# A change to a kernel

A Trainium2 kernel in raw Bass. Each change is traced through the code before it is run; then its result is given, and at the end why.

## The inputs

From the reference program:

~~~python
D_MODEL = 1024
BATCH = 1
SEQ = 512
DEPTH = 2
DEC_BATCH = 8
DEC_SEQ = 8
PAST_LEN = 4096
PAGE_SIZE = 128
N_MIXERS = 2
N_A_LAYERS = (DEPTH + 1) // 2
N_B_LAYERS = DEPTH // 2
HEAD_SIZE = 64
RWKV_HEADS = D_MODEL // HEAD_SIZE
DECAY_LORA = 64
AAA_LORA = 64
GATE_LORA = 128
GN_EPS = 6.4e-4
CONV_WIDTH = 31
LN_EPS = 1e-5
N_KEYS = 128
N_EXPERTS = N_KEYS * N_KEYS
PEER_HEADS = 8
PEER_TOPK = 16
PEER_DQ = 256
PEER_DK_HALF = PEER_DQ // 2
PEER_BLOCK = 128
RMS_EPS = 1e-6
kernel_name = "rwkv7_conformerconv_peer_hybrid_step"
_drawn_inputs = setup_inputs
def setup_inputs(seed: int = 0) -> dict:
    key = jax.random.key(seed)
    ks = iter(jax.random.split(key, 64))
    f32 = jnp.float32
    nrm = lambda shape, scale: jax.random.normal(next(ks), shape, f32) * scale
    D, A, Bn = D_MODEL, N_A_LAYERS, N_B_LAYERS
    H, N = RWKV_HEADS, HEAD_SIZE
    return {
        "x_prompt": nrm((BATCH, SEQ, D), 1.0),
        "x_sample": nrm((DEC_BATCH, DEC_SEQ, D), 1.0),
        "state_wkv": nrm((A, DEC_BATCH, H, N, N), 0.5),
        "state_shift": nrm((A, DEC_BATCH, D), 1.0),
        "state_conv": nrm((Bn, DEC_BATCH, CONV_WIDTH - 1, D), 0.5),
        "rwkv_mu": jax.random.uniform(next(ks), (A, 6, D), f32),
        "rwkv_w_rkv": nrm((A, 3, D, D), D ** -0.5),
        "rwkv_w0": nrm((A, D), 0.5) - 1.0,
        "rwkv_w1": nrm((A, D, DECAY_LORA), D ** -0.5),
        "rwkv_w2": nrm((A, DECAY_LORA, D), 0.5 * DECAY_LORA ** -0.5),
        "rwkv_a0": nrm((A, D), 0.1),
        "rwkv_a1": nrm((A, D, AAA_LORA), D ** -0.5),
        "rwkv_a2": nrm((A, AAA_LORA, D), 0.5 * AAA_LORA ** -0.5),
        "rwkv_g1": nrm((A, D, GATE_LORA), D ** -0.5),
        "rwkv_g2": nrm((A, GATE_LORA, D), GATE_LORA ** -0.5),
        "rwkv_k_k": 0.85 + nrm((A, D), 0.05),
        "rwkv_k_a": 1.0 + nrm((A, D), 0.05),
        "rwkv_r_k": nrm((A, H, N), 0.1),
        "rwkv_ln_w": 1.0 + nrm((A, D), 0.05),
        "rwkv_ln_b": nrm((A, D), 0.01),
        "rwkv_w_o": nrm((A, D, D), D ** -0.5),
        "conv_w_pw1": nrm((Bn, D, 2 * D), D ** -0.5),
        "conv_b_pw1": nrm((Bn, 2 * D), 0.01),
        "conv_w_dw": nrm((Bn, CONV_WIDTH, D), CONV_WIDTH ** -0.5),
        "conv_b_dw": nrm((Bn, D), 0.01),
        "conv_ln_g": 1.0 + nrm((Bn, D), 0.05),
        "conv_ln_b": nrm((Bn, D), 0.01),
        "conv_w_pw2": nrm((Bn, D, D), D ** -0.5),
        "conv_b_pw2": nrm((Bn, D), 0.01),
        "norm_mix": 1.0 + nrm((DEPTH, D), 0.05),
        "norm_ffn": 1.0 + nrm((DEPTH, D), 0.05),
        "peer_w_q": nrm((DEPTH, D, PEER_HEADS * PEER_DQ), D ** -0.5),
        "peer_sub_keys": nrm((DEPTH, PEER_HEADS, 2, N_KEYS, PEER_DK_HALF), PEER_DK_HALF ** -0.5),
        "peer_u": nrm((DEPTH, N_EXPERTS, D), D ** -0.5),
        "peer_v": nrm((DEPTH, N_EXPERTS, D), PEER_HEADS ** -0.5),
        "norm_final": 1.0 + nrm((D,), 0.05),
    }
def setup_inputs(seed=0):
    import zlib
    import numpy as np
    out = dict(_drawn_inputs(seed))
    spreads = {}
    factors = {'rwkv_ln_b': 2.774,
     'conv_b_pw1': 4.516,
     'conv_b_dw': 3.308,
     'conv_ln_b': 4.989,
     'conv_b_pw2': 3.636}
    for name, (base, spread) in spreads.items():
        noise = np.random.default_rng([zlib.crc32(name.encode()), seed]).standard_normal(out[name].shape)
        drawn = base * np.exp(spread * noise) if base else spread * noise
        out[name] = __import__('jax').numpy.asarray(drawn.astype(out[name].dtype))
    for name, factor in factors.items():
        out[name] = (out[name] * factor).astype(out[name].dtype)
    return out
~~~

## The kernel

This version passes the check below. Parts that the changes do not touch are left out, as marked.

~~~python
import concourse.bass as bass
from concourse import mybir
from contextlib import ExitStack
import numpy as np
F32 = mybir.dt.float32
U32 = mybir.dt.uint32
ALU = mybir.AluOpType
ACT = mybir.ActivationFunctionType
AX = mybir.AxisListType
P = 128
D = 1024
C = D // P
T = 512
SB, ST = 8, 8
NS = SB * ST
N = T + NS
HALF = N // 2
NB = T // P
HD = 64
TAPS = 31
PAST = TAPS - 1
HEADS, TOPK, NKEYS = 8, 16, 128
# ... lines 23 to 29 left out
 NMIX0, NMIX1, NFFN0, NFFN1, NFIN, TAP0) = (0, 6, 7, 8, 9, 10, 11, 12, 13, 14, 15, 16, 17, 18,
                                            19, 20, 21, 22, 23, 24)
NPAR = TAP0 + TAPS
class Steps:
    def __init__(self, sem, names, start=0, a_pass_ahead=False):
        self.sem, self.names, self.next = sem, list(names), 0
        self.start = len(self.names) if a_pass_ahead else start
    def value(self, name, i=0):
        return i * len(self.names) + (self.start + self.names.index(name) + 1)
# ... lines 39 to 46 left out
    def at(self, name):
        assert self.names[self.next] == name, (name, self.names[self.next])
        self.next = (self.next + 1) % len(self.names)
        return self.sem
class Region:
    def __init__(self, tensor, at=0):
        self.tensor, self.at = tensor, at
# ... lines 54 to 71 left out
def rmsnorm(nc, K, gain, out, store=None, ahead=()):
    n = K.name()
    act_s = Steps(K.sem(f"{n}_act"), [f"square{c}" for c in range(C)] + ["root"])
# ... lines 75 to 78 left out
    root, inv = K.small[:, 2 * N:3 * N], K.small[:, 3 * N:4 * N]
    with nc.Block() as block:
        @block.scalar
        def _(act):
# ... lines 83 to 87 left out
            act.activation(halves(root), of_banks(K.ps, 0), ACT.Sqrt,
                                      bias=K.eps[:, 0:1], scale=1.0 / D).then_inc(act_s.at("root"), 1)
# ... lines 90 to 99 left out
            dve.wait_ge(act_s.sem, act_s.value("root"))
# ... lines 101 to 190 left out
def wkv(nc, K, I, xm, y_out, hid_wa, hid_g, R, wo_loaded, x_back):
# ... lines 192 to 196 left out
    at, rt, bt, kt = (factors[:, j, :] for j in range(4))
# ... lines 198 to 267 left out
    ps = K.ps
# ... lines 269 to 282 left out
    with nc.Block() as block:
        @block.sync
        def _(sp):
# ... lines 286 to 297 left out
            for j, m in enumerate(weight):
                sp.dma_start(K.w[j], I["w_rkv"][m]).then_inc(wl[j], 16)
            sp.wait_ge(zeroed, 1)
            load_state(0)
            for i in range(C):
                if i < C - 1:
                    for j, name in enumerate(("k1", "r1", "v1")):
                        sp.wait_ge(pe_s.sem, pe_s.value(f"{name}.{i}"))
                        sp.dma_start(K.w[j], I["w_rkv"][3 * (i + 1) + weight[j]]).then_inc(wl[j], 16)
                    sp.wait_ge(act_s.sem, act_s.value(f"k1.{i}"))
                    sp.wait_ge(dve_s.sem, dve_s.value(f"rk.{i}"))
                    sp.dma_start(prm, I["cpar"][i + 1]).then_inc(prm_loaded, 16)
                    sp.wait_ge(pe_s.sem, pe_s.value(f"g.{i}"))
                    sp.dma_start(low2, I["low2"][i + 1]).then_inc(low_loaded, 16)
                else:
                    for j, name in enumerate(("k1", "r1")):
                        sp.wait_ge(pe_s.sem, pe_s.value(f"{name}.{i}"))
                        sp.dma_start(K.w[j], I["w_o"][j]).then_inc(wo_loaded[j], 16)
# ... lines 316 to 320 left out
                for e in range(2):
                    q = of_head(e)
                    sp.dma_start(I["o_wkv_p"][i, q], state[q, q]).then_inc(p_stored, 16)
            sp.wait_ge(dve_s.sem, dve_s.value(f"y.{C - 1}"))
            sp.dma_start(K.x[:, X_EARLY:C, :], I["x"][:, X_EARLY:C, :]).then_inc(x_back, 16)
            store_s_state(C - 1)
            sp.dma_start(K.x[:, 0:X_EARLY, :], I["x"][:, 0:X_EARLY, :]).then_inc(x_back, 16)
# ... lines 328 to 587 left out
        def _(act):
            def decay_and_rate(n, h):
                act.wait_ge(pe_s.sem, pe_s.value(f"wa{h}.{n}"))
                act.activation(sg[:, of_half(h)], ps[:, 2, 0:HALF], ACT.Sigmoid, bias=prm[:, W0:W0 + 1]).then_inc(act_s.at(f"w{h}.{n}"), 1)
                act.activation(av[:, of_half(h)], ps[:, 3, 0:HALF], ACT.Sigmoid, bias=prm[:, A0:A0 + 1]).then_inc(act_s.at(f"a{h}.{n}"), 1)
            def key(n, h):
                act.wait_ge(pe_s.sem, pe_s.value(f"k{h}.{n}"))
                act.activation(k_s[:, of_half(h)], ps[:, 2 + h, 0:HALF], ACT.Copy)
                act.activation(sq[:, of_half(h)], ps[:, 2 + h, 0:HALF], ACT.Square, scale=prm[:, K_K:K_K + 1]).then_inc(act_s.at(f"k{h}.{n}"), 1)
# ... lines 597 to 599 left out
            def key_norm(n, h):
                act.wait_ge(pe_s.sem, pe_s.value(f"n{h}.{n}"))
                act.activation(nrm[:, of_half(h)], ps[:, 2 + h, 0:HALF], ACT.Sqrt).then_inc(act_s.at(f"n{h}.{n}"), 1)
            def value(n, h):
                act.wait_ge(pe_s.sem, pe_s.value(f"v{h}.{n}"))
                act.activation(v_s[:, of_half(h)], ps[:, 2 + h, 0:HALF], ACT.Copy).then_inc(act_s.at(f"v{h}.{n}"), 1)
            def exps(n, part):
# ... lines 607 to 611 left out
                if part == 2:
                    act.activation(e_prev, lprev, ACT.Exp, scale=-KAPPA)
                    act.activation(esc[:, n % 2], sc, ACT.Exp, scale=-KAPPA).then_inc(act_s.at(f"exps.{n}"), 1)
# ... lines 615 to 627 left out
            for i in range(C):
# ... lines 629 to 631 left out
                for e, bank in enumerate((6, 7)):
                    act.wait_ge(pe_s.sem, pe_s.value(f"gram_L{e}.{i}"))
                    act.activation(L[:, e], by_block(ps[:, bank, 0:NB * HD]), ACT.Copy)
                    act.activation(L_low[HD:P, e], by_block(ps[HD:P, bank, NB * HD:2 * NB * HD]), ACT.Copy).then_inc(act_s.at(f"gram_L{e}.{i}"), 1)
# ... lines 636 to 696 left out
                act.activation(ysq, yc, ACT.Square).then_inc(act_s.at(f"ysq.{i}"), 1)
                act.wait_ge(pe_s.sem, pe_s.value(f"var.{i}"))
                act.activation(halves(sd), of_banks(ps, 0), ACT.Sqrt, bias=K.eps[:, 1:2], scale=1.0 / HD).then_inc(act_s.at(f"sd.{i}"), 1)
        @block.vector
        def _(dve):
            tt, ts, stt = dve.tensor_tensor, dve.tensor_scalar, dve.scalar_tensor_tensor
            dve.memset(s_state, 0.0).then_inc(zeroed, 1)
            dve.memset(XT, 0.0)
            def logs(n):
# ... lines 706 to 719 left out
                tt(lprev, cum, sg, ALU.subtract).then_inc(dve_s.at(f"logs.{n}"), 1)
            def rated_key(n):
# ... lines 722 to 724 left out
                stt(out=kf, in0=kf, scalar=1.0, in1=k_s, op0=ALU.add, op1=ALU.mult).then_inc(dve_s.at(f"kf.{n}"), 1)
            def reciprocal(view, part):
                at = slice(part * N // 4, (part + 1) * N // 4)
                dve.reciprocal(view[:, at], view[:, at])
# ... lines 729 to 732 left out
            def unit_key(n):
                dve.drain()
                stt(out=kk, in0=k_s, scalar=prm[:, K_K:K_K + 1], in1=nrm, op0=ALU.mult, op1=ALU.mult).then_inc(dve_s.at(f"kk.{n}"), 1)
            def bonus_terms(n):
                dve.wait_ge(act_s.sem, act_s.value(f"r1.{n}"))
                stt(out=rk, in0=r_s, scalar=prm[:, R_K:R_K + 1], in1=kf, op0=ALU.mult, op1=ALU.mult).then_inc(dve_s.at(f"rk.{n}"), 1)
# ... lines 739 to 747 left out
            def new_sample_state(i):
# ... lines 749 to 751 left out
                tt(s_state, s_state, unsq(esc[:, i % 2, 3 * NB:3 * NB + SB], 2, P), ALU.mult).then_inc(dve_s.at(f"s_state.{i}"), 1)
# ... lines 753 to 781 left out
            for i in range(C):
# ... lines 783 to 786 left out
                tt(halves(bon[i % 2]), of_banks(ps, 2), halves(v_s), ALU.mult).then_inc(dve_s.at(f"bonus.{i}"), 1)
                for e in range(2):
                    dve.wait_ge(pe_s.sem, pe_s.value(f"gram_LT{e}.{i}"))
                    tt(XTd[:, e], by_block(ps[:, 4 + e, 0:NB * HD]), unsq(lev(0, 1), 1, NB), ALU.mult).then_inc(dve_s.at(f"maskLT{e}.{i}"), 1)
                dve.drain()
                for e in range(2):
                    tt(XTd[:, e], XTd[:, e], unsq(K.ident2, 1, NB), ALU.add).then_inc(dve_s.at(f"level0_{e}.{i}"), 1)
                banks = {("G", 0): 0, ("G", 1): 1, ("RB", 0): 2, ("RB", 1): 6, ("RK", 0): 3, ("RK", 1): 7}
                for name, dst, mask in (("G", G, K.m_before), ("RB", RB, K.m_upto), ("RK", RK, K.m_upto)):
                    for e in range(2):
                        dve.wait_ge(pe_s.sem, pe_s.value(f"gram_{name}{e}.{i}"))
                        tt(dst[:, e], by_block(ps[:, banks[name, e], :]), unsq(mask, 1, NB), ALU.mult).then_inc(dve_s.at(f"gram{name}{e}.{i}"), 1)
# ... lines 799 to 801 left out
                for l in range(1, LEVELS):
                    for g in range(2):
                        dve.wait_ge(pe_s.sem, pe_s.value(f"dXT{l}_{g}.{i}"))
                        if l < LEVELS - 1:
                            rows = later(XTd[:, :, 2 * g:2 * g + 2].rearrange("p e b f -> p e (b f)"), l)
                            tt(rows, rows, packed(ps[:, 4 * g:4 * g + 2, D_AT:D_AT + HD], l), ALU.add).then_inc(dve_s.at(f"XT{l}_{g}.{i}"), 1)
# ... lines 808 to 836 left out
                tt(scoT, sLT, unsq(lev(1, 1)[0:NS, 0:NS], 1, 2), ALU.mult).then_inc(dve_s.at(f"s_gram.{i}"), 1)
# ... lines 838 to 843 left out
                tt(sco, sL, unsq(lev(2, 0)[0:NS, 0:NS], 1, 2), ALU.mult).then_inc(dve_s.at(f"s_X1.{i}"), 1)
# ... lines 845 to 848 left out
                tt(sXT, sXT, ps[0:NS, 4, 0:2 * NS].rearrange("p (e f) -> p e f", f=NS), ALU.add).then_inc(dve_s.at(f"s_X2.{i}"), 1)
# ... lines 850 to 857 left out
                tt(sr_tok, s_rows[0:NS, :], ps[0:NS, 4, 0:P], ALU.add).then_inc(dve_s.at(f"s_RT.{i}"), 1)
# ... lines 859 to 870 left out
                tt(uv_exp[0:NS], unsq(su_tok, 1, SB), unsq(K.seq_of[0:NS], 2, P), ALU.mult).then_inc(dve_s.at(f"s_exp.{i}"), 1)
# ... lines 872 to 874 left out
                stt(out=halves(yc), in0=of_banks(ps, 0), scalar=-1.0 / HD, in1=halves(y_s),
                    op0=ALU.mult, op1=ALU.add).then_inc(dve_s.at(f"yc.{i}"), 1)
# ... lines 877 to 908 left out
    def until(self, row):
        while self.now < row:
            yield
def retrieval_and_conv(nc, K, I, wo_loaded, x_back):
# ... lines 913 to 915 left out
    UNITS, WIDTH, FROM = ((0, 1), (2, 3, 4)), (256, 320), (0, 256)
# ... lines 917 to 919 left out
    START = [sum(PICKS[u] for _, _, u in SEQ[:s]) for s in range(len(SEQ) + 1)]
    PASSES = [(p, head) for p in range(4) for head in range(HEADS)]
    FIRST = [SEQ.index((p, head, UNITS[p % 2][0])) for p, head in PASSES]
    PHASE_ROW = [START[FIRST[p * HEADS]] for p in range(4)] + [START[-1]]
    ASK = [START[max(FIRST[q] - LEAD, 0)] - 20 if FIRST[q] > LEAD else -1 for q in range(len(PASSES))]
    STAGES = [(p, u) for p in range(4) for u in UNITS[p % 2]]
    last_of = lambda p, u: SEQ.index((p, HEADS - 1, u))
    R = Region(K.arena)
    h = [R.cut(C, w) for w in WIDTH]
    tok_at, tok = [], []
# ... lines 930 to 932 left out
    cv = [Region(K.arena, tok_at[half]).cut(C, WIDTH[half]) for half in range(2)]
# ... lines 934 to 950 left out
    wb = [R.cut(C, P) for _ in range(2)]
# ... lines 952 to 954 left out
    root, inv, mean = (R.cut(WIDTH[1]) for _ in range(3))
# ... lines 956 to 959 left out
    dotted, diag_ready, row_done = K.sem("dotted"), K.sem("diag_ready"), K.sem("row_done")
    index_ready, topped, exped, shared, staged = (K.sem(x) for x in ("index_ready", "topped", "exped", "shared", "staged"))
    wl = [K.sem(f"w_q{j}") for j in range(2)]
    bl, small, stored, out_stored = ([K.sem(f"bg_w{j}") for j in range(2)], [K.sem(f"conv_state{j}") for j in range(2)],
# ... lines 964 to 967 left out
    each = lambda n, x: [f"{n}.{x}{c}" for c in range(C)]
    rounds = lambda half: 4 if half == 0 else 5
    def turned(n, half, x):
        return [f"{n}.{x}{r}" for r in range(rounds(half) if x != "copy" or half == 0 else 6)]
    TASKS = [("linear", "wA", 0), ("norm", "n0A", 0), ("tok", "k0A", 0),
# ... lines 973 to 980 stand in the diff
            act_names += each(n, "square") + [f"{n}.root"]
            pe_names += each(n, "summed")
            dve_names += each(n, "out")
        if kind == "tok":
            act_names += ([f"{n}.twice"] if half else []) + turned(n, half, "copy")
            pe_names += turned(n, half, "copy")
        if kind == "flush":
            pe_names += turned(n, half, "turn")
            dve_names += turned(n, half, "added")
        if kind == "linear":
            pe_names += each(n, "product")
            dve_names += each(n, "into_x")
        if kind == "conv":
            pe_names += [f"{n}.projected0"] + [f"{n}.{x}" for c in range(C) for x in (f"tapped{c}", f"projected{c + 1}")
                                               if x != f"projected{C}"] + [f"{n}.total"] + each(n, "varied") + each(n, "product")
# ... lines 996 to 1001 stand in the diff
    BANK = (5, 6)
    def cols(half):
        return slice(FROM[half], FROM[half] + WIDTH[half])
    def of_unit(u):
        m = P if u < NB else NS
        return slice(u * P, u * P + m), slice(u * P - FROM[u // 2 if u < NB else 1], u * P - FROM[u // 2 if u < NB else 1] + m)
    def times(p):
        if p == 0:
            return dict(linear=4, norm=4 + 3 * C + 4, tok=4 + 3 * C + 18)
        half = (p + 1) % 2
        t = dict(flush=8)
        t["norm"] = t["flush"] + 2 * rounds(half) + 2
        if p == 3:
            return t
        t["project"] = t["norm"] + 12
# ... lines 1017 to 1023 left out
    with nc.Block() as block:
        @block.sync
        def _(sp):
            tick = Tick()
            def load_query(q):
# ... lines 1029 to 1031 left out
                for j in range(2):
                    if q == 0:
                        sp.wait_ge(pe_b.sem, pe_b.value(f"wA.product{C - 2 + j}"))
                    sp.dma_start(K.w9[j], I["w_q"][p // 2, 2 * head + j]).then_inc(wl[j], 16)
            def conv_loads(n, half, t):
                past, loads = half * 2 * C, [0, 0]
                for c in range(C):
                    yield from tick.until(t["project"] - 8 if c == 0 else t["conv"] + (c - 1) * t["chunk"] + 5)
                    if c:
                        sp.wait_ge(pe_b.sem, pe_b.value(f"{n}.projected{c - 1}"))
                    else:
                        sp.wait_ge(pe_b.sem, pe_b.value(f"{('wB', 'cA')[half]}.product{C - 1}"))
                    for j in range(2):
                        sp.dma_start(wb[j], I["w_pw1"][2 * c + j]).then_inc(bl[j], 16)
                    if half:
                        if c >= 2:
                            sp.wait_ge(dve_b.sem, dve_b.value(f"{n}.tapped{c - 2}"))
                            sp.wait_ge(stored, 32 * (c - 1))
                        sp.dma_start(uss[c % 2][:, :, 0:PAST], I["state_conv"][c]).then_inc(small[c % 2], 16)
# ... lines 1051 to 1053 left out
                sp.wait_ge(pe_b.sem, pe_b.value(f"{n}.projected{C - 1}"))
                if half:
                    store(n, C - 1)
                for c in range(C):
                    if c >= 2:
                        yield from tick.until(t["linear"] + 3 * (c - 2) + 4)
                        sp.wait_ge(pe_b.sem, pe_b.value(f"{n}.product{c - 2}"))
                    sp.dma_start(wb[c % 2], I["w_pw2"][c]).then_inc(bl[c % 2], 16)
            def output_loads(t):
                for c in range(C):
                    if c >= 2:
                        yield from tick.until(t["linear"] + 3 * (c - 2) + 4)
                        sp.wait_ge(pe_b.sem, pe_b.value(f"wB.product{c - 2}"))
                    sp.dma_start(wb[c % 2], I["w_o"][c]).then_inc(bl[c % 2], 16)
            def store(n, c):
                sp.wait_ge(dve_b.sem, dve_b.value(f"{n}.glu{c}"))
                sp.dma_start(I["o_conv_p"][c], ups[c % 2][:, 2 * P:2 * P + PAST]).then_inc(stored, 16)
                sp.dma_start(I["o_conv_s"][c], uss[c % 2][:, :, ST:ST + PAST]).then_inc(stored, 16)
            def store_y(n, half, at):
                yield from tick.until(at)
# ... lines 1074 to 1079 stand in the diff
                    yield from output_loads(t)
                if p in (1, 2):
# ... lines 1082 to 1087 stand in the diff
            load_query(0)
            load_query(1)
            for p in range(4):
                work = beside(p)
                for n in range(PHASE_ROW[p], PHASE_ROW[p + 1]):
                    for q in range(1, len(PASSES) - 1):
                        if n == (ASK[q] + 17 if q > 1 else 0):
                            load_query(q + 1)
                    tick.now = n - PHASE_ROW[p]
                    next(work, None)
# ... lines 1098 to 1107 stand in the diff
            for s, (p, head, u) in enumerate(SEQ):
                pool.wait_ge(index_ready, s + 1)
                for j in range(PICKS[u]):
                    g = START[s] + j
                    pool.wait_ge(row_done, g + 1)
                    pool.indirect_dma_start(ring[:, g % RING, :], None, I["uv"][p // 2],
# ... lines 1114 to 1116 left out
        def _(pe):
            tick = Tick()
            def query(q, j, piece):
                p, head = PASSES[q]
                half = p % 2
                if piece == 0:
                    pe.wait_ge(wl[j], 16 * q + 16)
                    if j == 0 and head == 0:
                        pe.wait_ge(dve_b.sem, dve_b.value(f"{last_out[p]}.out{C - 1}"))
# ... lines 1126 to 1150 left out
            def combine_row(s, j):
# ... lines 1152 to 1154 left out
                if head == 0 and j == 0 and p:
                    freed = {(1, 2): (0, 0), (1, 3): (0, 1), (2, 0): (1, 2), (2, 1): (1, 3), (3, 2): (2, 0), (3, 3): (2, 1),
                             (3, 4): (1, 4)}
                    if (p, u) in freed:
                        pe.wait_ge(staged, STAGES.index(freed[p, u]) + 1)
# ... lines 1160 to 1166 left out
            def norm(n, half, at, free=None):
                for c in range(C):
                    yield from tick.until(at + c // 2)
                    if c == 0 and free:
                        pe.wait_ge(dve_b.sem, dve_b.value(free))
                    pe.wait_ge(act_b.sem, act_b.value(f"{n}.square{c}"))
                    pe.matmul(ps[:, 5, 0:WIDTH[half]], K.ones, cv[half][:, c, :], start=c == 0,
                              stop=c == C - 1).then_inc(pe_b.at(f"{n}.summed{c}"), 1)
            def to_tokens(n, half, at, norm_name):
                yield from tick.until(at)
                pe.wait_ge(dve_b.sem, dve_b.value(f"{norm_name}.out{C - 1}"))
                for i, u in enumerate(UNITS[half]):
                    for e in range(2):
                        r = 2 * i + e
                        yield from tick.until(at + 2 * r + (2 if u == NB else 0))
                        if r >= 2:
                            pe.wait_ge(act_b.sem, act_b.value(f"{n}.copy{r - 2}"))
                        if u == NB:
                            pe.wait_ge(act_b.sem, act_b.value(f"{n}.twice"))
                        for c in range(4):
                            src = h[half][:, 4 * e + c, of_unit(u)[1]] if u < NB else twice[:, 4 * e + c, :]
                            last = pe.transpose(ps[:, BANK[e], c * P:(c + 1) * P], src, K.ident)
                        last.then_inc(pe_b.at(f"{n}.copy{r}"), 1)
            def flush(n, half, at, stage):
                for i, u in enumerate(UNITS[half]):
                    for e in range(2 if u < NB else 1):
                        r = 2 * i + e
                        yield from tick.until(at + 2 * r)
                        pe.wait_ge(staged, STAGES.index((stage, u)) + 1)
                        if r >= 2:
                            pe.wait_ge(dve_b.sem, dve_b.value(f"{n}.added{r - 2}"))
                        for c in range(4):
# ... lines 1199 to 1204 stand in the diff
                    if c >= 2:
                        pe.wait_ge(dve_b.sem, dve_b.value(f"{n}.into_x{c - 2}"))
                    pe.wait_ge(loaded[c % 2], 16 * (before + c // 2) + 16)
                    for k in range(C):
                        yield from tick.until(at + 3 * c + k // 4)
                        last = pe.matmul(ps[:, BANK[c % 2], 0:WIDTH[half]], weights[c % 2][:, k, :], src[:, k, :],
                                         start=k == 0, stop=k == C - 1)
                    last.then_inc(pe_b.at(f"{n}.product{c}"), 1)
            def conv(n, half, t):
# ... lines 1214 to 1217 left out
                def project(c, at):
                    if c:
                        pe.wait_ge(dve_b.sem, dve_b.value(f"{n}.glu{c - 1}"))
                    for j, out in enumerate((ps[:, 5, 0:w], gate)):
                        if j == half and c:
                            yield from tick.until(at + 2)
                            pe.wait_ge(act_b.sem, act_b.value(f"{n}.tap_sum{c - 1}"))
# ... lines 1225 to 1228 left out
                    last.then_inc(pe_b.at(f"{n}.projected{c}"), 1)
                def taps(c, at):
                    pe.wait_ge(act_b.sem, act_b.value(f"{n}.diags{c}"))
                    pe.wait_ge(dve_b.sem, dve_b.value(f"{n}.glu{c}"))
# ... lines 1233 to 1237 left out
                    last.then_inc(pe_b.at(f"{n}.tapped{c}"), 1)
                def add_up(c):
                    pe.wait_ge(dve_b.sem, dve_b.value(f"{n}.tapped{c}"))
                    return pe.matmul(total, K.ones, cv[half][:, c, :], start=c == 0, stop=c == C - 1)
                yield from tick.until(t["project"])
                pe.wait_ge(dve_b.sem, dve_b.value(f"m1{'AB'[half]}.out{C - 1}"))
# ... lines 1244 to 1253 left out
                add_up(C - 1).then_inc(pe_b.at(f"{n}.total"), 1)
                for c in range(C):
                    yield from tick.until(t["ln"] + 4 + c // 2)
                    pe.wait_ge(act_b.sem, act_b.value(f"{n}.square{c}"))
                    pe.matmul(ps[:, 5, 0:w], K.ones, h[half][:, c, :], start=c == 0,
                              stop=c == C - 1).then_inc(pe_b.at(f"{n}.varied{c}"), 1)
                yield from tick.until(t["linear"])
                pe.wait_ge(act_b.sem, act_b.value(f"{n}.silu{C - 1}"))
                yield from linear(n, half, t["linear"], cv[half], wb, bl, half * 12 + C // 2 + C)
            def beside(p):
                t = times(p)
                if p == 0:
                    yield from linear("wB", 1, t["linear"], h[1], wb, bl, 0)
                    yield from norm("n0B", 1, t["norm"], f"wB.into_x{C - 1}")
                    yield from to_tokens("k0B", 1, t["tok"], "n0B")
                    return
                half = (p + 1) % 2
                x = "AB"[half]
                f = f"f{(p - 1) // 2}{x}"
                yield from flush(f, half, t["flush"], p - 1)
# ... lines 1274 to 1279 stand in the diff
                yield from norm(f"n1{x}", half, t["norm2"], f"c{x}.into_x{C - 1}")
                yield from to_tokens(f"k1{x}", half, t["tok"], f"n1{x}")
            tick.now = 10 ** 6
            for _ in linear("wA", 0, 0, h[0], K.w, wo_loaded, 0):
                pass
            for _ in norm("n0A", 0, 0, f"wA.into_x{C - 1}"):
                pass
            for row in range(15):
                ask(0, row)
            for _ in to_tokens("k0A", 0, 0, "n0A"):
                pass
            for row in range(15):
                ask(1, row)
            for p in range(4):
                work = beside(p)
                for s in range(len(SEQ)):
                    if SEQ[s][0] != p:
                        continue
                    for j in range(PICKS[SEQ[s][2]]):
                        combine_row(s, j)
                        n = START[s] + j
                        for q in range(2, len(PASSES)):
                            ask(q, n - ASK[q])
                        tick.now = n - PHASE_ROW[p]
                        next(work, None)
# ... lines 1305 to 1314 stand in the diff
            def take_query(q, j):
                w = WIDTH[PASSES[q][0] % 2]
                act.wait_ge(ask_pe.sem, ask_pe.value(f"q{j}_{q}"))
                last = act.activation(q_sb[:, j, 0:w], ps[:, 7, 0:w], ACT.Copy)
                if PASSES[q][0] % 2:
                    last = act.activation(q_sb[:, j, w:w + NS], ps[:, 7, w - NS:w], ACT.Copy)
                last.then_inc(ask_act.at(f"q{j}_{q}"), 1)
            def take_scores(q, name, u, n):
                p, head = PASSES[q]
                act.wait_ge(ask_pe.sem, ask_pe.value(f"{name}{q}"))
                if p >= 2 or head:
                    before = (p, head - 1, u + n - 1) if head else (p - 2, HEADS - 1, u + n - 1)
                    act.wait_ge(topped, SEQ.index(before) + 1)
# ... lines 1328 to 1345 left out
            def pair(s, j):
# ... lines 1347 to 1357 left out
                for k in range(2):
                    c = (g + k) % COLS
                    act.wait_ge(row_done, g + k + 1 + RING - DIAGS)
                    act.activation(diag[:, (g + k) % DIAGS, :], K.ident2, ACT.Copy, scale=coef[:, c:c + 1]).then_inc(diag_ready, 1)
            def stage(p, u):
                s = last_of(p, u)
                act.wait_ge(row_done, RING + START[s] + PICKS[u])
                if u < NB:
                    act.activation(tok[p % 2][:, u % 2, :].rearrange("p (a b) -> p a b", a=2),
                                   ps[:, 2 * (u % 2):2 * (u % 2) + 2, :], ACT.Copy).then_inc(staged, 1)
                else:
                    act.activation(tok[1][:, 2, 0:512], ps[:, 4, :], ACT.Copy).then_inc(staged, 1)
            def norm(n, half, at, x_ready):
                for c in range(C):
                    yield from tick.until(at + c // 2)
                    act.wait_ge(dve_b.sem, dve_b.value(x_ready(c)))
                    act.activation(cv[half][:, c, :], K.x[:, c, cols(half)], ACT.Square).then_inc(act_b.at(f"{n}.square{c}"), 1)
                yield from tick.until(at + 6)
# ... lines 1376 to 1381 stand in the diff
                    act.wait_ge(dve_b.sem, dve_b.value(f"{norm_name}.out{C - 1}"))
                    act.activation(twice.rearrange("p c (e f) -> p c e f", e=2),
                                   unsq(h[1][:, :, 2 * P:2 * P + NS], 2, 2), ACT.Copy).then_inc(act_b.at(f"{n}.twice"), 1)
                for i, u in enumerate(UNITS[half]):
                    for e in range(2):
                        r = 2 * i + e
                        yield from tick.until(at + 2 * r + 3 + (2 if u == NB else 0))
                        act.wait_ge(pe_b.sem, pe_b.value(f"{n}.copy{r}"))
                        act.activation(tok[half][:, i, e * 512:(e + 1) * 512], ps[:, BANK[e], :],
                                       ACT.Copy).then_inc(act_b.at(f"{n}.copy{r}"), 1)
            def conv(n, half, t):
# ... lines 1393 to 1395 left out
                for c in range(C):
                    at = t["conv"] + (c - 1) * t["chunk"]
                    for k in range(PE_TAPS):
                        yield from tick.until(t["project"] if c == 0 else at + 5 + k // 4)
                        if k == 0 and c:
                            act.wait_ge(pe_b.sem, pe_b.value(f"{n}.tapped{c - 1}"))
                        last = act.activation(tap_diags[:, k, :], K.ident2, ACT.Copy, scale=K.par[:, TAP0 + k, c:c + 1])
                    last.then_inc(act_b.at(f"{n}.diags{c}"), 1)
                    yield from tick.until(t["project"] + 6 if c == 0 else at + 10)
                    act.wait_ge(pe_b.sem, pe_b.value(f"{n}.projected{c}"))
                    if c:
                        act.wait_ge(dve_b.sem, dve_b.value(f"{n}.glu{c - 1}"))
                    act.activation(sg[:, 0:w], gate_in, ACT.Sigmoid, bias=K.par[:, B_PG, c:c + 1]).then_inc(act_b.at(f"{n}.gated{c}"), 1)
                    yield from tick.until(at + t["chunk"] + 4)
                    act.wait_ge(pe_b.sem, pe_b.value(f"{n}.tapped{c}"))
                    act.activation(cv[half][:, c, 0:2 * P], part, ACT.Identity,
                                   bias=K.par[:, B_DW, c:c + 1]).then_inc(act_b.at(f"{n}.tap_sum{c}"), 1)
                for c in range(C):
                    yield from tick.until(t["ln"] + 4 + c // 2)
                    act.wait_ge(dve_b.sem, dve_b.value(f"{n}.centred{c}"))
                    act.activation(h[half][:, c, :], cv[half][:, c, :], ACT.Square).then_inc(act_b.at(f"{n}.square{c}"), 1)
                yield from tick.until(t["ln"] + 10)
                act.wait_ge(pe_b.sem, pe_b.value(f"{n}.varied{C - 1}"))
                act.activation(root[:, 0:w], ps[:, 5, 0:w], ACT.Sqrt, bias=K.eps[:, 2:3], scale=1.0 / D).then_inc(act_b.at(f"{n}.root"), 1)
                for c in range(C):
                    yield from tick.until(t["ln"] + 14 + c // 2)
                    act.wait_ge(dve_b.sem, dve_b.value(f"{n}.scaled{c}"))
                    act.activation(cv[half][:, c, :], cv[half][:, c, :], ACT.Silu, bias=K.par[:, CLN_B, c:c + 1],
                                   scale=K.par[:, CLN_G, c:c + 1]).then_inc(act_b.at(f"{n}.silu{c}"), 1)
            def beside(p):
                t = times(p)
                if p == 0:
                    yield from norm("n0B", 1, t["norm"], lambda c: f"wB.into_x{c}")
                    yield from to_tokens("k0B", 1, t["tok"], "n0B")
                    return
                half = (p + 1) % 2
                x = "AB"[half]
# ... lines 1433 to 1438 stand in the diff
                yield from norm(f"n1{x}", half, t["norm2"], lambda c: f"c{x}.into_x{C - 1}")
                yield from to_tokens(f"k1{x}", half, t["tok"], f"n1{x}")
            tick.now = 10 ** 6
            for _ in norm("n0A", 0, 0, lambda c: f"wA.into_x{c}"):
                pass
            for row in range(18):
                ask(0, row)
            for _ in to_tokens("k0A", 0, 0, "n0A"):
                pass
# ... lines 1448 to 1451 left out
            for p in range(4):
                work = beside(p)
                for s in range(len(SEQ)):
# ... lines 1455 to 1457 left out
                    for j in range(0, picks, 2):
# ... lines 1459 to 1468 left out
                            ask(q, n - ASK[q])
                            ask(q, n + 1 - ASK[q])
                        tick.now = n + 1 - PHASE_ROW[p]
                        next(work, None)
                tick.now = 10 ** 6
# ... lines 1474 to 1481 stand in the diff
            tick = Tick()
            def top16(lists):
                for values, work, out_v, out_i in lists:
                    dve.max(out_v[:, 0:8], values)
                dve.drain()
# ... lines 1487 to 1543 left out
            def dot(s, j):
                p, head, u = SEQ[s]
                g = START[s] + j
                if head == 0 and j == 0 and u in (0, 2):
                    n = ("k0A", "k0B", "k1A", "k1B")[p]
                    dve.wait_ge(act_b.sem, act_b.value(turned(n, p % 2, "copy")[-1]))
                dve.wait_ge(here[g % RING], (g // RING + 1) * 16)
                row = ring[:, g % RING, 0:D]
                stt(out=row, in0=row, scalar=1.0, in1=tok[p % 2][:, UNITS[p % 2].index(u), :], op0=ALU.mult, op1=ALU.mult,
                    accum_out=dots[:, g % COLS:g % COLS + 1]).then_inc(dotted, 1)
            def norm(n, half, at, gain):
                w = WIDTH[half]
                yield from tick.until(at + 8)
                dve.wait_ge(act_b.sem, act_b.value(f"{n}.root"))
                dve.reciprocal(inv[:, 0:w], root[:, 0:w])
                dve.drain()
                for c in range(C):
                    yield from tick.until(at + 9 + c // 2)
                    stt(out=h[half][:, c, :], in0=K.x[:, c, cols(half)], scalar=K.par[:, gain, c:c + 1], in1=inv[:, 0:w],
                        op0=ALU.mult, op1=ALU.mult).then_inc(dve_b.at(f"{n}.out{c}"), 1)
            def linear(n, half, at, bias=None):
                for c in range(C):
                    yield from tick.until(at + 3 * c + 4)
                    dve.wait_ge(pe_b.sem, pe_b.value(f"{n}.product{c}"))
                    if n == "wA" and c == 0:
                        dve.wait_ge(x_back, 32)
                    dst = K.x[:, c, cols(half)]
# ... lines 1571 to 1576 stand in the diff
                        r = 2 * i + e
                        yield from tick.until(at + 2 * r + 3)
                        dve.wait_ge(pe_b.sem, pe_b.value(f"{n}.turn{r}"))
                        got = ps[:, BANK[r % 2], :].rearrange("p (c t) -> p c t", t=P)
                        to = u * P + e * HD
                        for k in range(2):
                            dst = K.x[:, 4 * k:4 * k + 4, to:to + HD]
                            last = tt(dst, dst, got[:, :, k * HD:(k + 1) * HD], ALU.add)
                        last.then_inc(dve_b.at(f"{n}.added{r}"), 1)
            def conv(n, half, t):
                w = WIDTH[half]
                def glu(c, up, us):
                    dve.wait_ge(act_b.sem, act_b.value(f"{n}.gated{c}"))
                    how = dict(scalar=K.par[:, B_PA, c:c + 1], op0=ALU.add, op1=ALU.mult)
                    if half == 0:
                        stt(out=up[:, PAST:], in0=ps[:, 5, 0:2 * P], in1=sg[:, 0:2 * P], **how).then_inc(dve_b.at(f"{n}.glu{c}"), 1)
                        dve.drain()
                        dve.tensor_copy(carry[:, c, :], up[:, 2 * P:])
                    else:
# ... lines 1596 to 1600 left out
                        stt(out=us[:, :, PAST:], in0=ps[:, 5, 2 * P:w].rearrange("p (b t) -> p b t", t=ST),
                            in1=sg[:, 2 * P:w].rearrange("p (b t) -> p b t", t=ST), **how).then_inc(dve_b.at(f"{n}.glu{c}"), 1)
# ... lines 1603 to 1615 left out
                for c in range(C):
# ... lines 1617 to 1628 left out
                    dve.wait_ge(act_b.sem, act_b.value(f"{n}.tap_sum{c}"))
# ... lines 1630 to 1635 left out
                    last.then_inc(dve_b.at(f"{n}.tapped{c}"), 1)
                at = t["ln"]
                yield from tick.until(at + 3)
                dve.wait_ge(pe_b.sem, pe_b.value(f"{n}.total"))
                ts(mean[:, 0:w], ps[:, 6 if half == 0 else 4, 0:w], 1.0 / D, None, ALU.mult)
                dve.drain()
                for c in range(C):
                    yield from tick.until(at + 3 + c // 4)
                    tt(cv[half][:, c, :], cv[half][:, c, :], mean[:, 0:w], ALU.subtract).then_inc(dve_b.at(f"{n}.centred{c}"), 1)
                yield from tick.until(at + 12)
                dve.wait_ge(act_b.sem, act_b.value(f"{n}.root"))
                dve.reciprocal(root[:, 0:w], root[:, 0:w])
                dve.drain()
                for c in range(C):
                    yield from tick.until(at + 13 + c // 4)
                    tt(cv[half][:, c, :], cv[half][:, c, :], root[:, 0:w], ALU.mult).then_inc(dve_b.at(f"{n}.scaled{c}"), 1)
                yield from linear(n, half, t["linear"], B_P2)
            def beside(p):
                t = times(p)
                if p == 0:
                    yield from linear("wB", 1, t["linear"])
                    yield from norm("n0B", 1, t["norm"], NFFN0)
                    return
                half = (p + 1) % 2
                x = "AB"[half]
# ... lines 1661 to 1666 stand in the diff
                yield from norm(f"n1{x}", half, t["norm2"], NFFN1)
            tick.now = 10 ** 6
            for _ in linear("wA", 0, 0):
                pass
            for _ in norm("n0A", 0, 0, NFFN0):
                pass
# ... lines 1673 to 1678 left out
            for p in range(4):
                work = beside(p)
                for s in range(len(SEQ)):
# ... lines 1682 to 1684 left out
                    for j in range(picks):
# ... lines 1686 to 1689 left out
                        if j in when and s + LEAD < len(SEQ):
                            if j != when[0]:
                                dve.drain()
                            choose(s + LEAD, when.index(j))
                        tick.now = START[s] + j - PHASE_ROW[p]
                        next(work, None)
# ... lines 1696 to 1705 stand in the diff
        sb = lambda name, shape: ctx.enter_context(nc.sbuf_tensor(name, shape, F32))[tuple(slice(None) for _ in shape)]
        self.x = sb("x", [P, C, N])
        self.par = sb("par", [P, NPAR, C])
        self.cst = sb("cst", [P, CST_COLS])
        self.level = sb("level", [P, 2 * LEVELS, P])
        self.wbuf = sb("wbuf", [P, 3 * (C + 1), P])
        self.eps = sb("eps", [P, 3])
        self.bias_cols = sb("bias_cols", [P, 2])
        self.arena = sb("arena", [P, ARENA])
        self.ps = ctx.enter_context(nc.psum_tensor("psum", [P, 8, 512], F32))[:, :, :]
        cut = Region(self.cst)
        self.ident, self.ones, self.headones = cut.cut(P), cut.cut(P), cut.cut(P)
# ... lines 1718 to 1730 left out
def build(nc, I):
    with ExitStack() as ctx:
        K = Kernel(nc, ctx)
# ... lines 1734 to 1736 left out
        K.small = K.arena[:, ARENA - 4 * N:ARENA]
# ... lines 1738 to 1740 left out
        R = Region(K.arena, work)
# ... lines 1742 to 1745 left out
        K.low, K.shift, K.new_shift = X.cut(C, 2 * P), X.cut(C, SB), X.cut(C, 1 + SB)
        low_loaded = K.sem("low1_loaded")
        rmsnorm(nc, K, NMIX0, h, ahead=[(K.low, I["low1"], low_loaded), (K.shift, I["shift"], low_loaded)])
# ... lines 1749 to 1771 left out
def kernel(**inputs):
# ... lines 1773 to 1785 left out
    par = np.stack(rows).reshape(NPAR, C, P)
# ... lines 1787 to 1816 left out
    I = {k: nc.dram_tensor(f"in_{k}", v.shape, F32, kind="ExternalInput").ap() for k, v in arrays.items()}
    I |= {k: nc.dram_tensor(f"out_{k}", s, F32, kind="ExternalOutput").ap() for k, s in outs.items()}
    I["uv"] = I["uv0"], I["uv1"]
    build(nc, I)
    got = run_bass_kernel_spmd(nc, [{f"in_{k}": con(v) for k, v in arrays.items()}], core_ids=[0]).results[0]
# ... lines 1822 to 1831 left out
~~~

## The check

Each version is built for the chip and then run in the instruction-level simulator with its race detector on. The run must end, and the outputs must be finite and agree with the reference within bounds. A version can fail by a data race, a semaphore race, a deadlock, NaN or inf, wrong values, a read of memory that it has not written, or a refusal by the build. The simulator fills memory that was never written with NaN and refuses most reads of bytes that still belong to an earlier tile.

## Change 1, to the kernel above

~~~diff
--- before.py
+++ after.py
@@ -973,8 +973,7 @@
              ("linear", "wB", 1), ("norm", "n0B", 1), ("tok", "k0B", 1),
              ("flush", "f0A", 0), ("norm", "m1A", 0), ("conv", "cA", 0), ("norm", "n1A", 0), ("tok", "k1A", 0),
              ("flush", "f0B", 1), ("norm", "m1B", 1), ("conv", "cB", 1), ("norm", "n1B", 1), ("tok", "k1B", 1),
-             ("flush", "f1A", 0), ("norm", "zA", 0),
-             ("flush", "f1B", 1), ("norm", "zB", 1)]
+             ("flush", "f1A", 0), ("norm", "zA", 0)]
     pe_names, act_names, dve_names = [], [], []
     for kind, n, half in TASKS:
         if kind == "norm":
@@ -996,6 +995,12 @@
             act_names += [f"{n}.{x}{c}" for c in range(C) for x in ("diags", "gated", "tap_sum")] + each(n, "square") + [f"{n}.root"] + each(n, "silu")
             dve_names += [f"{n}.{x}{c}" for c in range(C) for x in ("glu", "tapped")]
             dve_names += each(n, "centred") + each(n, "scaled") + each(n, "into_x")
+    pe_names += ["f1B.turn0", "f1B.turn1", "zB2.summed", "f1B.turn2", "f1B.turn3", "f1B.turn4", "zB3.summed", "zB4.summed"]
+    act_names += ["zB2.square", "zB2.root", "zB3.square", "zB4.square", "zB3.root", "zB4.root"]
+    dve_names += ["f1B.added0", "f1B.added1", "zB2.out", "f1B.added2", "f1B.added3", "f1B.added4", "zB3.out", "zB4.out"]
+    END = PHASE_ROW[4] - PHASE_ROW[3]
+    TURNS = {2: (0, 1), 3: (2, 3), NB: (4,)}
+    SUM_BANK = {2: 7, 3: 0, NB: 1}
     pe_b, act_b, dve_b = Steps(K.sem("bg_pe"), pe_names), Steps(K.sem("bg_act"), act_names), Steps(K.sem("bg_dve"), dve_names)
     last_out = ("n0A", "n0B", "n1A", "n1B")
     ps = K.ps
@@ -1074,6 +1079,9 @@
                 for c in range(C):
                     sp.wait_ge(dve_b.sem, dve_b.value(f"{n}.out{c}"))
                     sp.dma_start(I["o_y"][:, c, cols(half)], h[half][:, c, :]).then_inc(out_stored, 16)
+            def store_unit(u):
+                sp.wait_ge(dve_b.sem, dve_b.value(f"zB{u}.out"))
+                sp.dma_start(I["o_y"][:, :, of_unit(u)[0]], h[1][:, :, of_unit(u)[1]]).then_inc(out_stored, 16)
             def beside(p):
                 t = times(p)
                 if p == 0:
@@ -1082,6 +1090,8 @@
                     yield from conv_loads("cA" if p == 1 else "cB", p - 1, t)
                 if p == 3:
                     yield from store_y("zA", 0, t["norm"] + 14)
+                    yield from tick.until(END - 2)
+                    store_unit(2)
             for c in range(2, C):
                 sp.wait_ge(pe_b.sem, pe_b.value(f"wA.product{c - 2}"))
                 sp.dma_start(K.w[c % 2], I["w_o"][c]).then_inc(wo_loaded[c % 2], 16)
@@ -1098,10 +1108,10 @@
                 tick.now = 10 ** 6
                 for _ in work:
                     pass
-            for _ in store_y("zB", 1, 0):
-                pass
+            store_unit(3)
+            store_unit(NB)
             sp.wait_ge(stored, 32 * C)
-            sp.wait_ge(out_stored, 32 * C)
+            sp.wait_ge(out_stored, 16 * (C + 3))
         @block.gpsimd
         def _(pool):
             pool.memset(spare, 0.0).then_inc(row_done, RING)
@@ -1199,6 +1209,25 @@
                             at_col = (4 * e + c) * P
                             last = pe.transpose(ps[:, BANK[r % 2], c * P:(c + 1) * P], tok[half][:, i, at_col:at_col + P], K.ident)
                         last.then_inc(pe_b.at(f"{n}.turn{r}"), 1)
+            def turn_unit(u, at):
+                for r in TURNS[u]:
+                    yield from tick.until(at + 2 * (r - TURNS[u][0]))
+                    pe.wait_ge(staged, STAGES.index((3, u)) + 1)
+                    if r < 2:
+                        pe.wait_ge(act_b.sem, act_b.value("zA.root"))
+                    else:
+                        pe.wait_ge(dve_b.sem, dve_b.value(f"f1B.added{r - 2}"))
+                    for c in range(4):
+                        at_col = (4 * (r % 2) + c) * P
+                        last = pe.transpose(ps[:, BANK[r % 2], c * P:(c + 1) * P], tok[1][:, u - 2, at_col:at_col + P], K.ident)
+                    last.then_inc(pe_b.at(f"f1B.turn{r}"), 1)
+            def sum_unit(u, at):
+                yield from tick.until(at)
+                pe.wait_ge(act_b.sem, act_b.value(f"zB{u}.square"))
+                cols_x, cols_h = of_unit(u)
+                for c in range(C):
+                    last = pe.matmul(ps[:, SUM_BANK[u], 0:cols_h.stop - cols_h.start], K.ones, cv[1][:, c, cols_h], start=c == 0, stop=c == C - 1)
+                last.then_inc(pe_b.at(f"zB{u}.summed"), 1)
             def linear(n, half, at, src, weights, loaded, before):
                 for c in range(C):
                     yield from tick.until(at + 3 * c)
@@ -1274,6 +1303,8 @@
                 end = f"{f}.added{rounds(half) - 1}"
                 if p == 3:
                     yield from norm(f"z{x}", half, t["norm"], end)
+                    yield from turn_unit(2, END - 16)
+                    yield from sum_unit(2, END - 8)
                     return
                 yield from norm(f"m1{x}", half, t["norm"], end)
                 yield from conv(f"c{x}", half, t)
@@ -1305,10 +1336,12 @@
                 tick.now = 10 ** 6
                 for _ in work:
                     pass
-            for _ in flush("f1B", 1, 0, 3):
-                pass
-            for _ in norm("zB", 1, 0, f"f1B.added{rounds(1) - 1}"):
-                pass
+            for u in (3, NB):
+                for _ in turn_unit(u, 0):
+                    pass
+            for u in (3, NB):
+                for _ in sum_unit(u, 0):
+                    pass
         @block.scalar
         def _(act):
             tick = Tick()
@@ -1376,6 +1409,17 @@
                 act.wait_ge(pe_b.sem, pe_b.value(f"{n}.summed{C - 1}"))
                 act.activation(root[:, 0:WIDTH[half]], ps[:, 5, 0:WIDTH[half]], ACT.Sqrt, bias=K.eps[:, 0:1],
                                scale=1.0 / D).then_inc(act_b.at(f"{n}.root"), 1)
+            def square_unit(u, at):
+                yield from tick.until(at)
+                act.wait_ge(dve_b.sem, dve_b.value(f"f1B.added{TURNS[u][-1]}"))
+                cols_x, cols_h = of_unit(u)
+                act.activation(cv[1][:, :, cols_h], K.x[:, :, cols_x], ACT.Square).then_inc(act_b.at(f"zB{u}.square"), 1)
+            def root_unit(u, at):
+                yield from tick.until(at)
+                act.wait_ge(pe_b.sem, pe_b.value(f"zB{u}.summed"))
+                cols_h = of_unit(u)[1]
+                act.activation(root[:, cols_h], ps[:, SUM_BANK[u], 0:cols_h.stop - cols_h.start], ACT.Sqrt, bias=K.eps[:, 0:1],
+                               scale=1.0 / D).then_inc(act_b.at(f"zB{u}.root"), 1)
             def to_tokens(n, half, at, norm_name):
                 yield from tick.until(at)
                 if half:
@@ -1433,6 +1477,8 @@
                 end = f"f{(p - 1) // 2}{x}.added{rounds(half) - 1}"
                 if p == 3:
                     yield from norm(f"z{x}", half, t["norm"], lambda c: end)
+                    yield from square_unit(2, END - 9)
+                    yield from root_unit(2, END - 7)
                     return
                 yield from norm(f"m1{x}", half, t["norm"], lambda c: end)
                 yield from conv(f"c{x}", half, t)
@@ -1474,8 +1520,10 @@
                 for _ in work:
                     pass
             stage(3, NB)
-            for _ in norm("zB", 1, 0, lambda c: f"f1B.added{rounds(1) - 1}"):
-                pass
+            for step in (square_unit, root_unit):
+                for u in (3, NB):
+                    for _ in step(u, 0):
+                        pass
         @block.vector
         def _(dve):
             tt, ts, stt = dve.tensor_tensor, dve.tensor_scalar, dve.scalar_tensor_tensor
@@ -1571,6 +1619,27 @@
                     add = 0.0 if bias is None else K.par[:, bias, c:c + 1]
                     stt(out=dst, in0=ps[:, BANK[c % 2], 0:WIDTH[half]], scalar=add, in1=dst,
                         op0=ALU.add, op1=ALU.add).then_inc(dve_b.at(f"{n}.into_x{c}"), 1)
+            def add_unit(u, at):
+                for r in TURNS[u]:
+                    yield from tick.until(at + 2 * (r - TURNS[u][0]))
+                    dve.wait_ge(pe_b.sem, pe_b.value(f"f1B.turn{r}"))
+                    got = ps[:, BANK[r % 2], :].rearrange("p (c t) -> p c t", t=P)
+                    to = u * P + r % 2 * HD
+                    for k in range(2):
+                        dst = K.x[:, 4 * k:4 * k + 4, to:to + HD]
+                        last = tt(dst, dst, got[:, :, k * HD:(k + 1) * HD], ALU.add)
+                    last.then_inc(dve_b.at(f"f1B.added{r}"), 1)
+            def scale_unit(u, at):
+                yield from tick.until(at)
+                cols_x, cols_h = of_unit(u)
+                dve.wait_ge(act_b.sem, act_b.value(f"zB{u}.root"))
+                dve.reciprocal(inv[:, cols_h], root[:, cols_h])
+                dve.drain()
+                for c in range(C):
+                    yield from tick.until(at + 1 + c // 4)
+                    last = stt(out=h[1][:, c, cols_h], in0=K.x[:, c, cols_x], scalar=K.par[:, NFIN, c:c + 1], in1=inv[:, cols_h],
+                               op0=ALU.mult, op1=ALU.mult)
+                last.then_inc(dve_b.at(f"zB{u}.out"), 1)
             def flush(n, half, at):
                 for i, u in enumerate(UNITS[half]):
                     for e in range(2 if u < NB else 1):
@@ -1661,6 +1730,8 @@
                 yield from flush(f"f{(p - 1) // 2}{x}", half, t["flush"])
                 if p == 3:
                     yield from norm(f"z{x}", half, t["norm"], NFIN)
+                    yield from add_unit(2, END - 13)
+                    yield from scale_unit(2, END - 5)
                     return
                 yield from norm(f"m1{x}", half, t["norm"], NMIX1)
                 yield from conv(f"c{x}", half, t)
@@ -1696,10 +1767,10 @@
                 tick.now = 10 ** 6
                 for _ in work:
                     pass
-            for _ in flush("f1B", 1, 0):
-                pass
-            for _ in norm("zB", 1, 0, NFIN):
-                pass
+            for step in (add_unit, scale_unit):
+                for u in (3, NB):
+                    for _ in step(u, 0):
+                        pass
 class Kernel:
     def __init__(self, nc, ctx):
         self.nc, self.ctx, self.phases = nc, ctx, 0
~~~

### Trace

1. The diff in order.
 - TASKS drops `f1B` and `zB`.
 - Names for unit steps are appended to `pe_names`, `act_names` and `dve_names`; END, TURNS and SUM_BANK (banks 7, 0, 1) are new.
 - sync: `store_unit` stores `h[1]` per unit to `o_y`; the last wait becomes `16 * (C + 3)`.
 - tensor: `turn_unit` (`tok[1]` into banks 5/6) and `sum_unit` (`cv[1]` into SUM_BANK). Unit 2 is placed in phase 3 at END-16 and END-8; units 3 and NB form the tail.
 - scalar: `square_unit` (`K.x` into `cv[1]`) and `root_unit` (bank into `root`), unit 2 at END-9 and END-7.
 - vector: `add_unit` and `scale_unit`, unit 2 at END-13 and END-5; the old whole-half flush and norm go.

2. Do the step names match the issue order? PE: unit 2 gives turn0, turn1, then zB2.summed. The tail gives turn2, turn3, turn4, zB3.summed, zB4.summed, which is the appended list. ACT: zB2.square, zB2.root, then squares 3 and 4, roots 3 and 4; it matches. DVE: added0, added1, zB2.out, added2 to added4, zB3.out, zB4.out; it matches. Phase 3 issues f1A and zA first, and they stand last in TASKS. The assert in `at` holds.

3. Store count. zA issues 8 DMAs at 16 each, the units issue 3. 16 * (8 + 3) = 176 equals `16 * (C + 3)`.

4. Slices. `of_unit(2)` is x 256:384, h 0:128. Unit 3 is 384:512 and 128:256. Unit NB is 512:576 and 256:320. `tok[1][:, u - 2]` gives rows 0, 1, 2, as `stage` writes them (`u % 2` = 0 and 1, then 2). For r = 4, `r % 2` is 0, so `at_col` covers 0:512, the part that `stage(3, NB)` writes, and `to` is 512. The index arithmetic equals that of `flush`.

5. Banks 5 and 6 for the turns. r = 0 and 1 wait on `zA.root`. That root reads bank 5, and it follows the f1A adds through `zA.square`, so bank 6 is free also. r = 2 waits for added0 (bank 5), r = 3 for added1 (bank 6), r = 4 for added2 (bank 5). These are closed by `pe.wait_ge(dve_b.sem, dve_b.value(f"f1B.added{r - 2}"))`.

6. SUM_BANK. Banks 0 and 1 held unit 2's sums, read by `stage(3, 2)`; turn0 waited on `staged` for it. Unit 3 accumulates in banks 2 and 3, NB in bank 4. Bank 7 carries queries, the last of which is asked well before row END-8 if the leads are ordinary; ASK's constant LEAD is left out. The sum for unit 2 also waits on an ACT square issued after the ACT reads of bank 7. No conflict shows.

7. Where do the squares go? The destination is `cv[1][:, :, cols_h]`, and
 `cv = [Region(K.arena, tok_at[half]).cut(C, WIDTH[half]) for half in range(2)]`
 puts `cv[1]` at `tok_at[1]`. By its name and place this is where `tok[1]` begins; lines 930-932, which fill both lists, are left out. The schedule fits that reading: in phase 1 `cv[0]` is used while dots read `tok[1]`, in phase 2 `cv[1]` is used while dots read `tok[0]`, and each half's norm follows its own flush. The old `zB` square waited for the last `added` of the half, so every transpose out of `tok[1]` had finished before its bytes were reused.

8. Offsets in fp32 elements. `tok[1]` rows: unit 2 at 0..1023, unit 3 at 1024..2047, NB at 2048..3071. `cv[1]` has chunks 320 wide, so unit 2's square writes 128 elements from c*320:
 - c = 0: 0..127; c = 3: 960..1087, already crossing into unit 3's row;
 - c = 4, 5, 6: 1280..1407, 1600..1727, 1920..2047, all inside unit 3's row;
 - c = 7: 2240..2367, inside NB's row.
 Question: are rows 1 and 2 of `tok[1]` dead by then?

9. Timing of that square. PICKS is left out, but NB must come after unit 2 in every head by UNITS, and the new steps are placed before END. With 16 picks per full unit and 8 for NB (64 tokens spread over 128 partitions), a phase is 8 * 40 = 320 rows: head 7 takes unit 2 in rows 280..295, unit 3 in 296..311, NB in 312..319. The square is due at END-9 = 311, before the NB rows. Its only wait is
 `act.wait_ge(dve_b.sem, dve_b.value(f"f1B.added{TURNS[u][-1]}"))`, that is added1, due on DVE at row 309.
 After added1 DVE goes on with dots, whose operand is
 `in1=tok[p % 2][:, UNITS[p % 2].index(u), :]`, here `tok[1][:, 2, :]` for NB.
 The printed waits in `dot` are on `copy` of k1B and on `here`, never on `zB2.square`. DVE first learns of the square through `zB2.root` at END-5 = 315. So NB dots before that point read 2240..2367 with nothing ordering them against the ACT write. ACT and DVE are separate instruction streams, ordered by semaphores alone, as the Trainium skill's architecture page states. Those reads race with the write. Dots after row 315 surely read squares instead of token data.

10. Does the wait for row 311's dots save it? ACT's `pair` may wait for dots up to its own row, which covers unit 3 only; a DVE dot of row 312 or 313 is later in DVE's program and needs nothing from the square among the printed lines. Lines 1682-1689 of the DVE loop are left out, but even a wait there on ACT would only turn the race into wrong data.

11. Unit 3's row is written too. `stage(3, 3)` writes `tok[1][:, 1, :]`, 1024..2047, on ACT once row 311 is done. If it follows the square, it overwrites chunks 3 to 6 of the squares, which PE's `sum_unit(2)` reads; `root_unit(2)`, due on ACT at END-7, waits for `zB2.summed`, so a stage issued after it follows those reads. If it came before, the square would destroy staged sums that turn2 and turn3 read later.

12. The tail has the same trouble. `square_unit(3)` waits for added3 and writes `cv[1][:, :, 128:256]`; chunk 6 is 1920 + 128 = 2048..2175. turn4 reads `tok[1][:, 2, 0:512]` = 2048..2559 and waits for added2 and `staged`. Added3 does not imply that turn4 has finished, so ACT's write races with PE's read.

13. Remaining places. `root[:, 0:128]` is rewritten after added1, which follows zA's reciprocal on DVE. `inv` is rewritten after DVE's wait on the unit's `root`, which follows the unit's add and so zA's reads of `inv`, with a drain before its reads. `h[1]` is rewritten after all queries of phase 3 on PE. The new activations are 3-D fp32 SBUF operands and the sums are 128 or 64 columns in one bank; both legal. No wait cycle appears: the staged wait for unit 2 rests on finished rows only.

14. Weighing. Names, banks, counts and indices hold. The per-unit square reuses bytes of `tok[1]` while NB still lives there. Unordered accesses (steps 9, 12) are met in the run before the outputs are compared; wrong sums would follow behind them. The forecast is a data race on the arena between ACT's `square_unit` writes and the `tok[1]` reads of DVE and PE, with wrong values as the second possibility.

Verdict before the run: it fails with a data race (chance of passing: 5 in 100).

### Result

The version failed with a data race.

~~~text
RaceCondition: Single-core race (core 0)
READ(arena) without proper synchronization with prior op WRITE(arena) which is Activation instruction #4026, but this READ is only synchronized with Activation instructions through #4014.
Prior Instruction I-27370 : ACT Activation wait:S[bg_dve]>=167 out=[dt.float32@arena_set+6656:[[41450, 128], [320, 8], [1, 128]]] in=[dt.float32@x_set+256:[[4608, 128], [576, 8], [1, 128]], 0, 1, 0] func=ActivationFunctionType.Square  update:S[bg_act]++1
Current Instruction I-33872 : DVE TensorScalarPtr wait:S[here0]>=1680 out=[dt.float32@arena_set+9728:[[41450, 128], [1, 1024]], dt.float32@arena_set+33568:[[41450, 128], [1, 1]]] in=[dt.float32@arena_set+9728:[[41450, 128], [1, 1024]], 1, dt.float32@arena_set+8704:[[41450, 128], [1, 1024]]] op0=AluOpType.mult reverse0=False op1=AluOpType.mult reverse1=False apply_transpose=False is_tensor_scalar_addr=False is_scalar_tensor_tensor=True is_tensor_tensor_scan=False negate_second_output=False  update:S[dotted]++1
~~~

## Trying a fix

Step 9 found it: `square_unit(2)` writes at arena 6656; its chunk 7 (8896 to 9023) lies in the dot's operand at 8704, `tok[1][:, 2, :]`. Squares need dead bytes per unit: `h[1]`, idle after the queries and rewritten by `scale_unit`, also cures step 12.

~~~diff
--- before.py
+++ after.py
@@ -1227,5 +1227,5 @@
                 cols_x, cols_h = of_unit(u)
                 for c in range(C):
-                    last = pe.matmul(ps[:, SUM_BANK[u], 0:cols_h.stop - cols_h.start], K.ones, cv[1][:, c, cols_h], start=c == 0, stop=c == C - 1)
+                    last = pe.matmul(ps[:, SUM_BANK[u], 0:cols_h.stop - cols_h.start], K.ones, h[1][:, c, cols_h], start=c == 0, stop=c == C - 1)
                 last.then_inc(pe_b.at(f"zB{u}.summed"), 1)
             def linear(n, half, at, src, weights, loaded, before):
@@ -1414,5 +1414,5 @@
                 act.wait_ge(dve_b.sem, dve_b.value(f"f1B.added{TURNS[u][-1]}"))
                 cols_x, cols_h = of_unit(u)
-                act.activation(cv[1][:, :, cols_h], K.x[:, :, cols_x], ACT.Square).then_inc(act_b.at(f"zB{u}.square"), 1)
+                act.activation(h[1][:, :, cols_h], K.x[:, :, cols_x], ACT.Square).then_inc(act_b.at(f"zB{u}.square"), 1)
             def root_unit(u, at):
                 yield from tick.until(at)
~~~

No square now touches `tok[1]`. `added1` follows PE's turns, likely issued after the last query on `h[1]`, so the ACT write is ordered. `scale_unit` overwrites the squares only after `root`, hence after the sums; units own disjoint columns. No count or space changes. The remaining risk is a left-out reader of `h[1]` or bank 7, or a wait cycle near the end that the race hid; both look unlikely. Chance of passing: 87 in 100.

The patched version passed the check.

The run confirms that the squares of all three units in `h[1]` clear the check; the patched version was not run on a chip. It does not show step 12 singly. The patch cures the fault and adds no wait. "No square now touches `tok[1]`" holds for the unit squares alone: the norms `n0B`, `m1B` and `n1B` still square into `cv[1]`. That `h[1]` is idle by then leans on left-out query lines.

## Why change 1 failed

A write into bytes that another engine still reads needs a wait ordered after that engine's last read. Before change 1 the `zB` square waited for the last `f1B` add, which came after every dot in DVE's order and after every turn; an add of one unit says nothing of the units still to come. A chip would be harmed: the Trainium skill's architecture overview has the engines run independently and calls unsynced access to the same memory a real hazard.

The trace in hindsight. The forecast was right. Steps 8 and 9 decided it: the strided write of unit 2 reaches NB's row, and `added1` alone gates it.

Step 7 placed `cv[1]` at the start of `tok[1]` with the lines left out; the message's offsets fit that. Step 9 assumed 16 and 8 picks, and its rows stay unprinted. Step 6 assumed ordinary leads. Step 10's doubt about a left-out ACT wait is settled for the reported dot: it had no such wait on the square. Step 13 is wrong to call the new activations 3-D SBUF operands: that holds for `square_unit`, while `root_unit` reads 2-D columns of a PSUM bank. Nothing turned on it.

The conflict of step 12 (turn4) was not reported by the run. The patched version does not have it, because its unit squares leave `cv[1]` for columns of `h[1]` that belong to one unit each.

To carry over. When a whole-buffer step is split into per-unit steps that start earlier, and its scratch aliases another buffer, compute which units' rows each write covers and check that the write is ordered after the last use of what those rows held.
